# A change to a kernel

A Trainium2 kernel in Tile. Each change is traced through the code before it is run; then its result is given, and at the end why.

## The inputs

From the reference program:

~~~python
D_MODEL = 1024
BATCH = 1
SEQ = 512
DEPTH = 1
NSA_HEADS = 8
NSA_HEAD_DIM = 64
NSA_KV_GROUPS = 2
NSA_WIDTH = NSA_HEADS * NSA_HEAD_DIM
NSA_KV_WIDTH = NSA_KV_GROUPS * NSA_HEAD_DIM
CMP_LEN = 32
CMP_STRIDE = 16
CMP_HIDDEN = 256
SLC_BLOCK = 64
SLC_TOPK = 16
WINDOW = 512
QUERY_BLOCK = 64
BIG = 1e9
SSD_HEADS = 8
SSD_HEAD_DIM = 64
SSD_WIDTH = SSD_HEADS * SSD_HEAD_DIM
SSD_GROUPS = 2
SSD_STATE = 128
SSD_CONV = 4
SSD_CHUNK = 128
DT_MIN = 0.001
DT_MAX = 0.1
MEM_LEN = 256
XA_HEADS = 4
XA_HEAD_DIM = 128
XA_WIDTH = XA_HEADS * XA_HEAD_DIM
MIX_WIDTH = NSA_WIDTH + SSD_WIDTH + XA_WIDTH
ROPE_THETA = 500000.0
ROPE_DIM = NSA_HEAD_DIM // 4
POS_OFFSET_MAX = 1024
EPS = 1e-6
kernel_name = "hymba_nsa_ssd_memory_layer"
_first_inputs = setup_inputs
_narrow_inputs = setup_inputs
~~~

The reference program's inputs, by name, type and shape:

~~~text
x: float32 [1, 512, 1024]
mem: float32 [1, 256, 1024]
positions: int32 [1, 512]
g_in: float32 [1, 1024]
w_in: float32 [1, 1024, 4384]
cmp_pos_k: float32 [1, 32, 64]
w_cmp1_k: float32 [1, 2048, 256]
w_cmp2_k: float32 [1, 256, 64]
cmp_pos_v: float32 [1, 32, 64]
w_cmp1_v: float32 [1, 2048, 256]
w_cmp2_v: float32 [1, 256, 64]
conv_w: float32 [1, 4, 1024]
conv_b: float32 [1, 1024]
dt_bias: float32 [1, 8]
a_log: float32 [1, 8]
d_skip: float32 [1, 8]
g_ssd_norm: float32 [1, 512]
g_mem: float32 [1, 1024]
w_mem_kv: float32 [1, 1024, 1024]
w_out: float32 [1, 1536, 1024]
g_final: float32 [1024]
~~~

## The kernel

This version passes the check below. Parts that the changes do not touch are left out, as marked.

~~~python
import math
from contextlib import ExitStack
import numpy as np
import concourse.bass as bass
import concourse.tile as tile
from concourse import mybir
from concourse._compat import with_exitstack
F32 = mybir.dt.float32
F32R = mybir.dt.float32r
I32 = mybir.dt.int32
AF = mybir.ActivationFunctionType
OP = mybir.AluOpType
AX = mybir.AxisListType
P = 128
S = 512
NT = 4
D = 1024
KT = 8
# ... lines 19 to 21 left out
QA, KC, VC, KS, VS, KW, VW, GL, GA, ZZ, XB, DT, QX, GX = (
    0, 512, 640, 768, 896, 1024, 1152, 1280, 1304, 1816, 2328, 3352, 3360, 3872)
INV = (1.0, 0.1939227432012558, 0.03760603070259094, 0.007292664609849453,
       0.0014142135623842478, 0.00027424818836152554, 5.3182957344688475e-05, 1.0313385246263351e-05)
C_ID, C_CAUS, C_TRI, C_MT, C_CADD, C_CMUL, C_II, C_INV, C_SGN, C_END = (
    0, 128, 256, 384, 512, 640, 768, 830, 831, 832)
# ... lines 28 to 34 stand in the diff
    c[:, C_ID:C_ID + P] = r == k
    c[:, C_CAUS:C_CAUS + P] = np.where(k <= r, 0.0, NEG)
    c[:, C_TRI:C_TRI + P] = r <= k
    c[:, C_MT:C_MT + P] = np.where(k >= r, 0.0, NEG)
# ... lines 39 to 54 left out
def hymba_kernel(ctx: ExitStack, tc: tile.TileContext, A, out, dbg=None):
    nc = tc.nc
    V, SC, G, T, SY = nc.vector, nc.scalar, nc.gpsimd, nc.tensor, nc.sync
    PS = bass.MemoryType.PSUM
    cp = ctx.enter_context(tc.tile_pool(name="consts", bufs=1))
# ... lines 60 to 65 stand in the diff
        if dbg is not None and name in dbg:
            SY.dma_start(dbg[name], ap)
    def split(src, hi, lo, on_act=True, lo_eng=None):
        if on_act:
            SC.activation(hi, src, AF.Copy)
        else:
            V.tensor_copy(hi, src)
        (lo_eng or V).tensor_tensor(lo, src, f(hi), op=OP.subtract)
# ... lines 74 to 80 left out
    cst = cp.tile([P, C_END], F32, name="cst")
# ... lines 82 to 90 left out
    ident = cst[:, C_ID:C_ID + P]
    caus = cst[:, C_CAUS:C_CAUS + P]
    def chunk(src, n):
        st = wp.tile([P, WMAX], F32, name="wst", tag="wst", bufs=2)
        SY.dma_start(st[:, :n], src)
        hi = wp.tile([P, WMAX], F32R, name="whi", tag="whi", bufs=3)
        lo = wp.tile([P, WMAX], F32R, name="wlo", tag="wlo", bufs=3)
# ... lines 98 to 102 left out
    half = cp.tile([P, 1], F32, name="mhalf")
    V.memset(half, -0.5)
    def rstd_of(ss, n, name):
        r = kp.tile([P, 1], F32, name=name, tag="rstd", bufs=6)
        V.tensor_scalar(r, ss, 1.0 / n, EPS, op0=OP.mult, op1=OP.add)
        r2 = kp.tile([P, 1], F32, name=name, tag="rstd", bufs=6)
        G.tensor_tensor(r2, r, half, op=OP.pow)
# ... lines 110 to 121 stand in the diff
        for b in range(2):
            SC.activation(h[:, 4 * b:4 * b + 4], ps[:, 4 * b:4 * b + 4], AF.Copy)
            V.tensor_tensor(l[:, 4 * b:4 * b + 4], ps[:, 4 * b:4 * b + 4], f(h[:, 4 * b:4 * b + 4]), op=OP.subtract)
    xh = cp.tile([P, KT, S], F32R, name="xh")
    xl = cp.tile([P, KT, S], F32R, name="xl")
    for i in range(NT):
        norm_turn(xt[i], gin, xh, xl, i * P)
# ... lines 129 to 137 left out
    V.tensor_scalar(kk, kk, MAGIC, None, op0=OP.subtract)
# ... lines 139 to 141 left out
    for c in (c1, c2, c3):
        V.scalar_tensor_tensor(ang, kk, -c, ang, op0=OP.mult, op1=OP.add)
    lim = 3.1415925
    V.tensor_scalar(ang, ang, lim, -lim, op0=OP.min, op1=OP.max)
    SC.activation(rs, ang, AF.Sin, scale=cst[:, C_SGN:C_SGN + 1])
    SC.activation(rc, ang, AF.Sin, scale=0.5)
    V.tensor_tensor(rc, rc, rc, op=OP.mult)
# ... lines 149 to 168 stand in the diff
        V.tensor_tensor(qr, ps, rc, op=OP.mult)
        G.tensor_tensor(sw, sw, rs, op=OP.mult)
        G.tensor_tensor(qr, qr, sw, op=OP.add)
        return qr
# ... lines 173 to 180 stand in the diff
            for r in range(2):
                SC.activation(a[64 * r:64 * r + 64, g], pv[64 * g:64 * g + 64, :, r], AF.Copy)
        fs = kp.tile([P, 16, 2, 62], F32R, name="fs", tag="m8", bufs=M8)
        for g in range(2):
            av = bass.AP(tensor=a.tensor, offset=a[:, g].offset, ap=[a.ap[0], [1, 16], [8, 31]])
            ft = kp.tile([P, 16, 31], F32, name="ft", tag="t2", bufs=T2)
            G.tensor_tensor(ft, av, prm[:, pcol:pcol + 16].unsqueeze(2).to_broadcast([P, 16, 31]), op=OP.add)
            h, l = fs[:, :, 0, 31 * g:31 * g + 31], fs[:, :, 1, 31 * g:31 * g + 31]
            V.tensor_copy(h, ft)
            V.tensor_tensor(l, ft, f(h), op=OP.subtract)
        return fs
    def compress_mlp(fs, wname):
        ph = pp.tile([P, 256], F32, name="ph", tag="pj", bufs=2)
        n = 0
        for c in range(4):
            hi, lo = chunk(A[wname][c], D)
            hi = hi.rearrange("p (j c) -> p j c", j=4)
            lo = lo.rearrange("p (j c) -> p j c", j=4)
            for jj in range(4):
                st = fs[:, 4 * c + jj].rearrange("p a b -> p (a b)")
# ... lines 201 to 268 stand in the diff
        for i in range(NT):
            ps = pp.tile([P, 280], F32, name="pjv", tag="pj", bufs=2)
            n = 0
            for k in range(KT):
                hi, lo = (w.rearrange("p (k c) -> p k c", c=280)[:, k % 3] for w in vch[k // 3])
# ... lines 274 to 320 stand in the diff
        SC.activation(pc, pc, AF.Exp)
        G.tensor_tensor(pc, pc, cm(C_CMUL), op=OP.mult)
# ... lines 323 to 390 stand in the diff
            hi, lo = chunk(A["wmk"][t], D)
            hi = hi.rearrange("p (k c) -> p k c", k=KT)
            lo = lo.rearrange("p (k c) -> p k c", k=KT)
            ps = pp.tile([P, MEM], F32, name="pjm", tag="pj", bufs=2)
            n = 0
            for k in range(KT):
# ... lines 397 to 402 stand in the diff
        for hf in range(2):
            ch = [chunk(A["wmv"][2 * hf + c], D) for c in range(2)]
            for m in range(2):
                ps = pp.tile([P, 256], F32, name="pjm", tag="pj", bufs=2)
                n = 0
                for k in range(KT):
                    hi, lo = (w.rearrange("p (k c) -> p k c", k=4)[:, k % 4] for w in ch[k // 4])
# ... lines 410 to 426 stand in the diff
            qs = slice(i * P, (i + 1) * P)
            for m, (a, b) in enumerate(((qh, kmh), (qh, kml), (ql, kmh))):
                T.matmul(s[:, i], lhsT=a[:, qs], rhs=b[:, h], start=m == 0, stop=m == 2)
        nm = kp.tile([P, 3, NT], F32, name="xnm", tag="xnm", bufs=2)
        V.tensor_reduce(nm[:, 0], s, axis=AX.X, op=OP.max)
        V.tensor_scalar(nm[:, 0], nm[:, 0], -scale, None, op0=OP.mult)
        p = kp.tile([P, NT, MEM], F32, name="xp", tag="b4", bufs=B4)
        for i in range(NT):
# ... lines 435 to 452 stand in the diff
        w = [kp.tile([P, NT, 8], F32, name="dw", tag="dw", bufs=6) for _ in range(5)]
        def bc(c):
            return prm[:, c:c + 8].unsqueeze(1).to_broadcast([P, NT, 8])
        V.tensor_tensor(w[0], dtr, bc(P_DTB), op=OP.add)
        V.tensor_scalar(w[1], w[0], -1.0, None, op0=OP.mult)
        V.tensor_tensor(w[1], w[0], w[1], op=OP.min)
        SC.activation(w[1], w[1], AF.Exp)
        V.tensor_scalar(w[2], w[1], 2.0, None, op0=OP.add)
        V.reciprocal(w[2], w[2])
        V.tensor_tensor(w[1], w[1], w[2], op=OP.mult)
        V.tensor_tensor(w[2], w[1], w[1], op=OP.mult)
# ... lines 464 to 466 left out
        V.scalar_tensor_tensor(w[3], w[3], 1.0, w[1], op0=OP.add, op1=OP.mult)
        V.tensor_scalar(w[3], w[3], 2.0, None, op0=OP.mult)
        V.scalar_tensor_tensor(dt, w[0], 0.0, w[3], op0=OP.max, op1=OP.add)
        dump("dt", dt)
        ea = kp.tile([P, 8], F32, name="ea", tag="dw", bufs=6)
        SC.activation(ea, prm[:, P_AL:P_AL + 8], AF.Exp)
        V.scalar_tensor_tensor(w[4], dt, -1.0, ea.unsqueeze(1).to_broadcast([P, NT, 8]), op0=OP.mult, op1=OP.mult)
        ps = pp.tile([P, 32], F32, name="pcs_", tag="pj", bufs=2)
        T.matmul(ps, lhsT=cst[:, C_TRI:C_TRI + P], rhs=w[4].rearrange("p a b -> p (a b)"), start=True, stop=True)
        acs = cp.tile([P, NT, 8], F32, name="acs")
# ... lines 477 to 483 stand in the diff
        eal = cp.tile([P, NT, 8], F32, name="eal")
        SC.activation(eal, acs, AF.Exp)
        lastb = cp.tile([P, NT, 8], F32, name="lastb")
        SY.dma_start(lastb, bass.AP(tensor=arow.tensor, offset=arow.offset + P - 1, ap=[[0, P], [8 * P, NT], [P, 8]]))
        dout = kp.tile([P, NT, 8], F32, name="dout", tag="dw", bufs=6)
        V.tensor_tensor(dout, lastb, acs, op=OP.subtract)
        SC.activation(dout, dout, AF.Exp)
        dtd = cp.tile([P, NT, 8], F32, name="dtd")
        V.tensor_tensor(dtd, dt, dout, op=OP.mult)
        dec = cp.tile([P, NT, 8], F32, name="dec")
# ... lines 494 to 500 stand in the diff
            SD["cw"] = cw
            SD["xs"] = kp.tile([P, NT, S], F32, name="xstok", tag="m8", bufs=M8)
            SD["bc"] = kp.tile([P, 4, S], F32, name="bct", tag="m8", bufs=M8)
            SD["bt"] = kp.tile([P, 2, 3, P], F32, name="btok", tag="b4", bufs=B4)
        cw = SD["cw"]
        acc = kp.tile([P, S], F32, name="cacc", tag="t2", bufs=T2)
        SC.activation(acc, ps, AF.Identity, scale=cw[:, 24 + t:25 + t], bias=cw[:, 32 + t:33 + t])
        for k in range(3):
            sh = 3 - k
            V.scalar_tensor_tensor(acc[:, sh:], ps[:, :S - sh], cw[:, 8 * k + t:8 * k + t + 1], acc[:, sh:],
                                   op0=OP.mult, op1=OP.add)
        th = kp.tile([P, S], F32, name="th2", tag="t2", bufs=T2)
        SC.activation(th, acc, AF.Tanh)
        if t < 4:
            u = kp.tile([P, S], F32, name="xst", tag="t2", bufs=T2)
        else:
            u = SD["bc"][:, t - 4]
            SD["b" if t < 6 else "c", t % 2] = u
        V.scalar_tensor_tensor(u, th, 1.0, acc, op0=OP.add, op1=OP.mult)
        if t < 4:
            pt = pp.tile([P, NT, P], F32, name="pxs", tag="pt", bufs=1)
            for c in range(NT):
                T.transpose(pt[:, c], u[:, c * P:(c + 1) * P], ident)
            SC.activation(SD["xs"][:, :, t * P:(t + 1) * P], pt, AF.Copy)
        elif t < 6:
            pt = pp.tile([P, NT, P], F32, name="pxs", tag="pt", bufs=1)
            for c in range(3):
# ... lines 528 to 534 stand in the diff
        w_ = 264 if hf == 0 else 256
        kc_ = 3 if hf == 0 else 4
        ch = [chunk(A[f"wz{hf}"][c][:, :min(kc_, KT - kc_ * c) * w_], min(kc_, KT - kc_ * c) * w_) for c in range(3 - hf)]
        for i in range(NT):
            ps = pp.tile([P, w_], F32, name="pjz", tag="pj", bufs=2)
            n = 0
            for k in range(KT):
                hi, lo = (w.rearrange("p (k c) -> p k c", c=w_)[:, k % kc_] for w in ch[k // kc_])
# ... lines 543 to 548 stand in the diff
    def hb(col):
# ... lines 550 to 560 stand in the diff
        ar = SD["arow"]
        SY.dma_start(R, bass.AP(tensor=ar.tensor, offset=ar.offset + c * 8 * P, ap=[[0, P], [P, 8], [1, P]]))
        V.tensor_tensor(R, R, SD["acs"][:, c].unsqueeze(2).to_broadcast([P, 8, P]), op=OP.subtract)
        G.tensor_tensor(R, R, cst[:, C_MT:C_MT + P].unsqueeze(1).to_broadcast([P, 8, P]), op=OP.add)
        SC.activation(R, R, AF.Exp)
        pcb = pp.tile([P, 2, P], F32, name="pcb", tag="pt", bufs=1)
        for g in range(2):
            T.matmul(pcb[:, g], lhsT=SD["b", g][:, cs], rhs=SD["c", g][:, cs], start=True, stop=True)
        for g in range(2):
            V.tensor_tensor(R[:, 4 * g:4 * g + 4], R[:, 4 * g:4 * g + 4],
# ... lines 571 to 576 stand in the diff
        y = kp.tile([P, S], F32, name="y", tag="t2", bufs=T2)
        G.tensor_tensor(h3(y), h3(xs), hb(prm[:, P_DS:P_DS + 8]), op=OP.mult)
        if c:
            for g in range(2):
                T.matmul(py[:, 1, 256 * g:256 * g + 256], lhsT=SD["c", g][:, cs],
                         rhs=SD["prev"][:, 256 * g:256 * g + 256], start=True, stop=True)
            yo = kp.tile([P, S], F32, name="yo", tag="t2", bufs=T2)
# ... lines 584 to 589 stand in the diff
            pst = pp.tile([P, S], F32, name="pst", tag="pt", bufs=1)
            for g in range(2):
                T.matmul(pst[:, 256 * g:256 * g + 256], lhsT=SD["bt"][:, g, c], rhs=xdd[:, 256 * g:256 * g + 256],
                         start=True, stop=True)
            new = kp.tile([P, S], F32, name="prev", tag="prev", bufs=2)
            if c == 0:
                SC.activation(new, pst, AF.Copy)
            else:
# ... lines 598 to 603 stand in the diff
        SC.activation(sq, y, AF.Square, scale=0.5, accum_out=ss)
# ... lines 605 to 614 stand in the diff
        SY.dma_start(gf, A["g_fin"].partition_broadcast(P))
        for i in range(NT):
            load_x(i)
        p0, p1 = (pp.tile([P, 2, S], F32, name="po2", tag="s", bufs=2) for _ in range(2))
        p2, p3 = (pp.tile([P, S], F32, name="po2", tag="pj", bufs=2) for _ in range(2))
        p4 = pp.tile([P, S], F32, name="po2", tag="pt", bufs=1)
        p5 = pp.tile([P, S], F32, name="po2", tag="po", bufs=1)
        ps = [(p0[:, 0], p0[:, 1]), (p1[:, 0], p1[:, 1]), (p2, p3), (p4, p5)]
# ... lines 623 to 631 stand in the diff
            for m, (x, w) in enumerate(((oh, hi), (oh, lo), (ol, hi))):
                for h in range(2):
                    T.matmul(ps[i][h], lhsT=x[:, q], rhs=w[:, h * S:h * S + S], start=n == 0 and m == 0,
                             stop=n == 11 and m == 2)
        for n, k in enumerate(order[:10]):
# ... lines 637 to 640 left out
        for i in range(NT):
# ... lines 642 to 644 left out
            for h in range(2):
                V.tensor_tensor(x[:, h * S:h * S + S], x[:, h * S:h * S + S], ps[i][h], op=OP.add)
            ss = kp.tile([P, 1], F32, name="ss", tag="ss", bufs=4)
            o = kp.tile([P, D], F32, name="ot", tag="b4", bufs=B4)
            SC.activation(o, x, AF.Square, accum_out=ss)
# ... lines 650 to 674 stand in the diff
DCOLS += [(XB + P * t, P) for t in range(8)] + [(QX + P * t, P) for t in range(4)]
DCOLS += [(GX + P * t, P) for t in range(4)]
def layout(inputs):
    f32 = np.float32
# ... lines 679 to 717 left out
def kernel(**inputs):
# ... lines 719 to 721 left out
    arrays, args = {}, {}
    for name, a in layout(inputs).items():
        arrays[f"in_{name}"] = a
        args[name] = nc.dram_tensor(f"in_{name}", a.shape, mybir.dt.from_np(a.dtype), kind="ExternalInput").ap()
# ... lines 726 to 730 left out
~~~

## The check

Each version is built for the chip and then run in the instruction-level simulator with its race detector on. The run must end, and the outputs must be finite and agree with the reference within bounds. A version can fail by a data race, a semaphore race, a deadlock, NaN or inf, wrong values, a read of memory that it has not written, or a refusal by the build. The simulator fills memory that was never written with NaN and refuses most reads of bytes that still belong to an earlier tile. Tile gives a tile its slot at its first write; tiles of one tag take their slots in the order in which the code first writes them, while other ready work may be reordered; a deadlock over slots is found when the kernel is built. The race detector takes semaphore waits and drains, with what follows from them, as order. Queue order serves between TensorE's matmuls and transposes, except in the row-tile case below; on another engine it does not order a compute instruction's write after an earlier compute instruction's read, whatever the distance. It also counts as data races, when nothing orders them, two engines on one PSUM bank and 32-partition quadrant, reads included; two matmuls from different row tiles of one tiling mode into one bank and quadrant; and two Pool instructions in which different Q7 cores both read or both write the same 16 partitions, the cores being counted from each operand's start partition. A wait on an engine's compute instruction covers its earlier compute instructions. Most reads of SBUF or PSUM bytes last written under another tensor's name are refused, padding included.

## Change 1, to the kernel above

~~~diff
--- before.py
+++ after.py
@@ -28,7 +28,7 @@
 P_CW, P_CB, P_DTB, P_AL, P_DS, P_PK, P_PV, P_W2K, P_W2V, P_GS, P_END = (
     0, 32, 40, 48, 56, 64, 80, 96, 224, 352, 356)
 WMAX = 1024
-B4, T2, M8, QB = 5, 6, 5, 6
+B4, T2, M8, QB = 5, 6, 8, 6
 def shape_constants():
     c = np.zeros((P, C_END), np.float32)
     r, k = np.arange(P)[:, None], np.arange(P)[None, :]
@@ -60,6 +60,7 @@
     wp = ctx.enter_context(tc.tile_pool(name="weights", bufs=4))
     kp = ctx.enter_context(tc.tile_pool(name="work", bufs=2))
     pp = ctx.enter_context(tc.tile_pool(name="psum", bufs=1, space=PS))
+    ctx.enter_context(tc.manual_schedule())
     def f(ap):
         return ap.bitcast(F32)
     def dump(name, ap):
@@ -110,12 +111,11 @@
         return r2
     def norm_turn(src, grow, hi, lo, col):
         ss = kp.tile([P, 1], F32, name="ss", tag="ss", bufs=4)
-        xn = kp.tile([P, D], F32, name="xn", tag="b4", bufs=B4)
-        SC.activation(xn, src, AF.Square, accum_out=ss)
+        ps = pp.tile([P, KT, P], F32, name="pturn", tag="s", bufs=2)
+        SC.activation(ps.rearrange("p k c -> p (k c)"), src, AF.Square, accum_out=ss)
         r = rstd_of(ss, D, "rx")
         xn2 = kp.tile([P, D], F32, name="xn", tag="b4", bufs=B4)
         V.scalar_tensor_tensor(xn2, src, r, grow, op0=OP.mult, op1=OP.mult)
-        ps = pp.tile([P, KT, P], F32, name="pturn", tag="s", bufs=2)
         for k in range(KT):
             T.transpose(ps[:, k], xn2[:, k * P:(k + 1) * P], ident)
         h, l = hi[:, :, col:col + P], lo[:, :, col:col + P]
@@ -149,20 +149,18 @@
     V.tensor_scalar(rc, rc, -2.0, 1.0, op0=OP.mult, op1=OP.add)
     dump("rc", rc)
     dump("rs", rs)
-    def passes(hi_a, lo_a, hi_b, lo_b):
-        return ((hi_a, hi_b), (hi_a, lo_b), (lo_a, hi_b))
-    def proj_d(idx, ps=None):
+    done = set()
+    def proj_d(idx):
         hi, lo = chunk(A["wd"][idx], D)
         hi = hi.rearrange("p (k c) -> p k c", k=KT)
         lo = lo.rearrange("p (k c) -> p k c", k=KT)
         ps = pp.tile([P, S], F32, name="pj", tag="pj", bufs=2)
-        n = 0
         for k in range(KT):
-            for w, x in ((hi, xh), (lo, xh), (hi, xl)):
-                T.matmul(ps, lhsT=w[:, k], rhs=x[:, k], start=n == 0, stop=n == 3 * KT - 1)
-                n += 1
+            for m, (w, x) in enumerate(((hi, xh), (lo, xh), (hi, xl))):
+                T.matmul(ps, lhsT=w[:, k], rhs=x[:, k], start=k == 0 and m == 0, stop=k == KT - 1 and m == 2)
+            yield 0.65
         return ps
-    def rotate(ps, shape, cc, ss_, name):
+    def rotate(ps):
         sw = kp.tile([P, S], F32, name="sw", tag="t2", bufs=T2)
         qr = kp.tile([P, S], F32, name="qr", tag="t2", bufs=T2)
         V.stream_shuffle(sw, ps, SWAP)
@@ -173,8 +171,8 @@
     dtiles = {}
     for n_, (c0, w) in enumerate(DCOLS):
         dtiles[c0] = n_
-    def compress_in(c0, pcol, name):
-        ps = proj_d(dtiles[c0])
+    def compress_in(c0, pcol):
+        ps = yield from proj_d(dtiles[c0])
         a = kp.tile([P, 2, 256], F32, name="cin", tag="t2", bufs=T2)
         pv = ps.rearrange("p (u r) -> p u r", r=2)
         for g in range(2):
@@ -201,68 +199,74 @@
                 for w in (hi, lo):
                     T.matmul(ph[:124], lhsT=st, rhs=w[:, jj], start=n == 0, stop=n == 31)
                     n += 1
-        hs = kp.tile([P, 256], F32, name="hs", tag="t1", bufs=4)
+            yield 0.87
+        hs = kp.tile([P, 256], F32, name="hs", tag="t1", bufs=3)
         SC.activation(hs[:124], ph[:124], AF.Copy)
         pt = pp.tile([P, 2, 62], F32, name="pht", tag="pj", bufs=2)
         for m in range(2):
             T.matmul(pt[:, m], lhsT=hs[:124, m * P:(m + 1) * P], rhs=cst[:124, C_II:C_II + 62], start=True, stop=True)
-        th = kp.tile([P, 2, 62], F32, name="th", tag="t1", bufs=4)
+        th = kp.tile([P, 2, 62], F32, name="th", tag="t1", bufs=3)
         SC.activation(th, pt, AF.Tanh, scale=0.5)
-        ht = kp.tile([P, 2, 62], F32, name="ht", tag="t1", bufs=4)
+        ht = kp.tile([P, 2, 62], F32, name="ht", tag="t1", bufs=3)
         V.scalar_tensor_tensor(ht, th, 1.0, pt, op0=OP.add, op1=OP.mult)
         return ht
     AT = {}
-    def keys():
+    def keys_c():
         kcs = cp.tile([P, 2, 2, 32], F32R, name="kcs")
         V.memset(f(kcs), 0.0)
-        vcs = cp.tile([64, 2, P], F32R, name="vcs")
-        V.memset(f(vcs), 0.0)
-        fsk = compress_in(KC, P_PK, "k")
-        ht = compress_mlp(fsk, "w1k")
+        fsk = yield from compress_in(KC, P_PK)
+        yield from z_half(1)
+        ht = yield from compress_mlp(fsk, "w1k")
         pk = pp.tile([P, 62], F32, name="pk", tag="pj", bufs=2)
         for m in range(2):
             T.matmul(pk[:64], lhsT=prm[:, P_W2K + 64 * m:P_W2K + 64 * m + 64], rhs=ht[:, m], start=m == 0, stop=m == 1)
-        kc = kp.tile([64, 2, 31], F32, name="kc", tag="t1", bufs=4)
+        kc = kp.tile([64, 2, 31], F32, name="kc", tag="t1", bufs=3)
         SC.activation(kc.rearrange("p a b -> p (a b)"), pk[:64], AF.Copy, scale=0.5)
-        ksw = kp.tile([64, 2, 31], F32, name="ksw", tag="t1", bufs=4)
+        ksw = kp.tile([64, 2, 31], F32, name="ksw", tag="t1", bufs=3)
         V.stream_shuffle(ksw, kc, SWAP)
         cb_ = rc[0:64, 31::16].unsqueeze(1).to_broadcast([64, 2, 31])
         sb_ = rs[0:64, 31::16].unsqueeze(1).to_broadcast([64, 2, 31])
         V.tensor_tensor(kc, kc, cb_, op=OP.mult)
         V.tensor_tensor(ksw, ksw, sb_, op=OP.mult)
         V.tensor_tensor(kc, kc, ksw, op=OP.add)
-        dump("kc", kc)
         V.tensor_copy(kcs[0:64, :, 0, 0:31], kc)
         V.tensor_tensor(kcs[0:64, :, 1, 0:31], kc, f(kcs[0:64, :, 0, 0:31]), op=OP.subtract)
         V.tensor_copy(kcs[64:128, :, 1, 0:31], f(kcs[0:64, :, 0, 0:31]))
         V.tensor_copy(kcs[64:128, :, 0, 0:31], f(kcs[0:64, :, 1, 0:31]))
-        fsv = compress_in(VC, P_PV, "v")
-        ht = compress_mlp(fsv, "w1v")
+        AT["kcs"] = kcs
+    def values_c():
+        vcs = cp.tile([64, 2, P], F32R, name="vcs")
+        V.memset(f(vcs), 0.0)
+        fsv = yield from compress_in(VC, P_PV)
+        yield from q_tile(0)
+        ht = yield from compress_mlp(fsv, "w1v")
         for g in range(2):
             pv = pp.tile([P, 64], F32, name="pv", tag="pj", bufs=2)
             for m in range(2):
                 T.matmul(pv[:31], lhsT=ht[:, m, 31 * g:31 * g + 31], rhs=prm[:, P_W2V + 64 * m:P_W2V + 64 * m + 64],
                          start=m == 0, stop=m == 1)
-            vc = kp.tile([32, 64], F32, name="vc", tag="t1", bufs=4)
+            vc = kp.tile([32, 64], F32, name="vc", tag="t1", bufs=3)
             SC.activation(vc[:31], pv[:31], AF.Copy, scale=0.5)
             V.tensor_copy(vcs[0:31, g, 0:64], vc[:31])
             V.tensor_tensor(vcs[0:31, g, 64:128], vc[:31], f(vcs[0:31, g, 0:64]), op=OP.subtract)
             V.tensor_copy(vcs[32:64, g], f(vcs[0:32, g]))
-        dump("vcs", f(vcs))
-        kst = [kp.tile([P, 2, NT, 2, P], F32R, name=f"kst{g}", tag="m8", bufs=M8) for g in range(2)]
-        ksA = [k[:, 0] for k in kst]
-        ksB = [k[:, 1] for k in kst]
-        for b, c0 in ((0, KS), (1, KW)):
-            kr = rotate(proj_d(dtiles[c0]), None, None, None, "k")
-            dump(f"kr{b}", kr)
-            krv = kr.rearrange("p (j c) -> p j c", j=NT)
-            for g in range(2):
-                r, o = 64 * g, 64 - 64 * g
-                X, Y = (ksA[g], ksB[g]) if g == 0 else (ksB[g], ksA[g])
-                SC.activation(X[r:r + 64, :, b], krv[r:r + 64], AF.Copy)
-                V.tensor_tensor(Y[r:r + 64, :, b], krv[r:r + 64], f(X[r:r + 64, :, b]), op=OP.subtract)
-                SC.activation(Y[o:o + 64, :, b], f(X[r:r + 64, :, b]), AF.Copy)
-                V.tensor_copy(X[o:o + 64, :, b], f(Y[r:r + 64, :, b]))
+        AT["vcs"] = vcs
+    def keys(b, c0):
+        if b == 0:
+            kst = [kp.tile([P, 2, NT, 2, P], F32R, name=f"kst{g}", tag="m8", bufs=M8) for g in range(2)]
+            AT["ksA"] = [k[:, 0] for k in kst]
+            AT["ksB"] = [k[:, 1] for k in kst]
+        ksA, ksB = AT["ksA"], AT["ksB"]
+        kr = rotate((yield from proj_d(dtiles[c0])))
+        krv = kr.rearrange("p (j c) -> p j c", j=NT)
+        for g in range(2):
+            r, o = 64 * g, 64 - 64 * g
+            X, Y = (ksA[g], ksB[g]) if g == 0 else (ksB[g], ksA[g])
+            SC.activation(X[r:r + 64, :, b], krv[r:r + 64], AF.Copy)
+            V.tensor_tensor(Y[r:r + 64, :, b], krv[r:r + 64], f(X[r:r + 64, :, b]), op=OP.subtract)
+            SC.activation(Y[o:o + 64, :, b], f(X[r:r + 64, :, b]), AF.Copy)
+            V.tensor_copy(X[o:o + 64, :, b], f(Y[r:r + 64, :, b]))
+    def values():
         vst = kp.tile([P, NT, 2, 2, P], F32R, name="vst", tag="m8", bufs=M8)
         gate = cp.tile([P, NT, 24], F32, name="gate")
         vch = [chunk(A["wv"][c][:, :840 if c < 2 else 560], 840 if c < 2 else 560) for c in range(3)]
@@ -274,47 +278,49 @@
                 for x, w in ((xh, hi), (xh, lo), (xl, hi)):
                     T.matmul(ps, lhsT=x[:, k, i * P:(i + 1) * P], rhs=w, start=n == 0, stop=n == 23)
                     n += 1
+                yield 0.36
             src = ps[:, 0:256].rearrange("p (a c) -> p a c", a=4)
             vv = vst[:, i].rearrange("p b g c -> p (b g) c")
             SC.activation(vv[:, :, 0:64], src, AF.Copy)
             V.tensor_tensor(vv[:, :, 64:128], src, f(vv[:, :, 0:64]), op=OP.subtract)
             SC.activation(gate[:, i], ps[:, 256:280], AF.Tanh, scale=0.5)
         V.tensor_scalar(gate, gate, 1.0, 0.5, op0=OP.add, op1=OP.mult)
-        dump("gate", gate)
-        AT.update(kcs=kcs, vcs=vcs, ksA=ksA, ksB=ksB, vst=vst, gate=gate)
+        AT.update(vst=vst, gate=gate)
     def silu2(ps, dst, w=S):
         th = kp.tile([P, S], F32, name="th2", tag="t2", bufs=T2)
         SC.activation(th[:, :w], ps, AF.Tanh, scale=0.5)
         V.scalar_tensor_tensor(dst, th[:, :w], 1.0, ps, op0=OP.add, op1=OP.mult)
     qst, gat = {}, {}
     def q_tile(t):
-        qr = rotate(proj_d(dtiles[QA + P * t]), None, None, None, "q")
+        qr = rotate((yield from proj_d(dtiles[QA + P * t])))
         for e in range(2):
             q = kp.tile([P, S], F32R, name="qst", tag="qst", bufs=QB)
             qst[2 * t + e] = q
             r, o = 64 * e, 64 - 64 * e
             SC.activation(q[r:r + 64], qr[r:r + 64], AF.Copy, scale=0.125)
             V.scalar_tensor_tensor(q[o:o + 64], qr[r:r + 64], 0.125, f(q[r:r + 64]), op0=OP.mult, op1=OP.subtract)
+        done.add(("q", t))
     def ga_tile(t):
-        ps = proj_d(dtiles[GA + P * t])
+        ps = yield from proj_d(dtiles[GA + P * t])
         gat[t] = kp.tile([P, S], F32, name="gat", tag="qst", bufs=QB)
         silu2(ps, gat[t])
-    OT = {}
-    oall = cp.tile([P, 12, S], F32, name="oall")
-    def unit(g, i):
-        n = i + 1
-        kcs, vcs, ksA, ksB, vst, gate = (AT[k] for k in ("kcs", "vcs", "ksA", "ksB", "vst", "gate"))
-        qs = slice(i * P, n * P)
-        sc = pp.tile([P, 4, 32], F32, name="sc", tag="pt", bufs=1)
-        for e in range(4):
-            for ab in range(2):
-                T.matmul(sc[:, e], lhsT=qst[4 * g + e][:, qs], rhs=kcs[:, g, ab], start=ab == 0, stop=ab == 1)
-        pc = kp.tile([P, 4, 32], F32, name="pc", tag="pc", bufs=1)
-        st = kp.tile([P, 4, 4], F32, name="st", tag="st", bufs=2)
+        done.add(("ga", t))
+    O = {}
+    def cmp_soft(t):
+        g = t // 2
+        kcs, gate = AT["kcs"], AT["gate"]
+        sc = pp.tile([P, NT, 2, 32], F32, name="sc", tag="pt", bufs=1)
+        for i in range(NT):
+            for e in range(2):
+                for ab in range(2):
+                    T.matmul(sc[:, i, e], lhsT=qst[2 * t + e][:, i * P:(i + 1) * P], rhs=kcs[:, g, ab],
+                             start=ab == 0, stop=ab == 1)
+        pc = kp.tile([P, NT, 2, 32], F32, name="pc", tag="pc", bufs=1)
+        st = kp.tile([P, 4, NT, 2], F32, name="st", tag="st", bufs=2)
         def b4(col):
-            return col.unsqueeze(2).to_broadcast([P, 4, 32])
+            return col.unsqueeze(3).to_broadcast([P, NT, 2, 32])
         def cm(c):
-            return cst[:, c + 32 * i:c + 32 * i + 32].unsqueeze(1).to_broadcast([P, 4, 32])
+            return cst[:, c:c + P].rearrange("p (i n) -> p i n", i=NT).unsqueeze(2).to_broadcast([P, NT, 2, 32])
         V.tensor_tensor(pc, sc, cm(C_CADD), op=OP.add)
         V.tensor_reduce(st[:, 0], pc, axis=AX.X, op=OP.max)
         V.tensor_tensor(pc, pc, b4(st[:, 0]), op=OP.subtract)
@@ -323,68 +329,107 @@
         V.tensor_reduce(st[:, 1], pc, axis=AX.X, op=OP.add)
         V.tensor_scalar(st[:, 1], st[:, 1], 1e-30, None, op0=OP.max)
         V.reciprocal(st[:, 2], st[:, 1])
-        V.tensor_tensor(st[:, 3], st[:, 2], gate[:, i, 12 * g:12 * g + 12:3], op=OP.mult)
+        V.tensor_tensor(st[:, 3], st[:, 2], gate[:, :, 6 * t:6 * t + 6:3], op=OP.mult)
         G.tensor_tensor(pc, pc, b4(st[:, 3]), op=OP.mult)
-        ptc = pp.tile([P, 4, P], F32, name="ptc", tag="pt", bufs=1)
-        for e in range(4):
-            T.transpose(ptc[0:32, e], pc[:, e], ident)
-        pcs = kp.tile([64, 4, P], F32R, name="pcs", tag="pcs", bufs=1)
+        return pc
+    def cmp_turn(pc):
+        ptc = pp.tile([P, NT, 2, P], F32, name="ptc", tag="s", bufs=2)
+        for i in range(NT):
+            for e in range(2):
+                T.transpose(ptc[0:32, i, e], pc[:, i, e], ident)
+        pcs = kp.tile([64, NT, 2, P], F32R, name="pcs", tag="pcs", bufs=1)
         SC.activation(pcs[0:32], ptc[0:32], AF.Copy)
         V.tensor_tensor(pcs[32:64], ptc[0:32], f(pcs[0:32]), op=OP.subtract)
-        po = pp.tile([P, 4, P], F32, name="po", tag="po", bufs=1)
-        T.matmul(po, lhsT=vcs[:, g], rhs=pcs, start=True, stop=False)
-        ex = []
-        for e in range(4):
-            h = 4 * g + e
-            s = pp.tile([P, NT, 2, P], F32, name="sc2", tag="s", bufs=2)
-            for j0 in range(0, n, 2):
-                j1 = min(n, j0 + 2)
-                for m, kk_ in enumerate((ksA[g], ksB[g])):
-                    T.matmul(s[:, j0:j1], lhsT=qst[h][:, qs], rhs=kk_[:, j0:j1], start=m == 0, stop=m == 1)
-            V.tensor_tensor(s[:, i], s[:, i], caus.unsqueeze(1).to_broadcast([P, 2, P]), op=OP.add)
-            nm = kp.tile([P, 2], F32, name="nm", tag="nm", bufs=8)
-            V.tensor_reduce(nm, s[:, :n].rearrange("p j b k -> p b j k"), axis=AX.XY, op=OP.max, negate=True)
-            p = kp.tile([P, NT, 2, P], F32, name="pr", tag="b4", bufs=B4)
-            rsum = kp.tile([P, 2], F32, name="rsum", tag="nm", bufs=8)
+        return pcs
+    def soft(t, i, e):
+        g, h, n = t // 2, 2 * t + e, i + 1
+        gate = AT["gate"]
+        s = pp.tile([P, NT, 2, P], F32, name="sc2", tag="s", bufs=2)
+        for j0 in range(0, n, 2):
+            j1 = min(n, j0 + 2)
+            for m, kk_ in enumerate((AT["ksA"][g], AT["ksB"][g])):
+                T.matmul(s[:, j0:j1], lhsT=qst[h][:, i * P:(i + 1) * P], rhs=kk_[:, j0:j1], start=m == 0, stop=m == 1)
+        V.tensor_tensor(s[:, i], s[:, i], caus.unsqueeze(1).to_broadcast([P, 2, P]), op=OP.add)
+        nm = kp.tile([P, 2], F32, name="nm", tag="nm", bufs=8)
+        V.tensor_reduce(nm, s[:, :n].rearrange("p j b k -> p b j k"), axis=AX.XY, op=OP.max, negate=True)
+        p = kp.tile([P, NT, 2, P], F32, name="pr", tag="b4", bufs=B4)
+        rsum = kp.tile([P, 2], F32, name="rsum", tag="nm", bufs=8)
+        for b in range(2):
+            SC.activation(p[:, :n, b], s[:, :n, b], AF.Exp, bias=nm[:, b:b + 1], accum_out=rsum[:, b:b + 1])
+        rr = kp.tile([P, 2], F32, name="rr", tag="nm", bufs=8)
+        V.tensor_scalar(rsum, rsum, 1e-30, None, op0=OP.max)
+        V.reciprocal(rr, rsum)
+        for b in range(2):
+            c = 3 * h + 1 + b
+            G.tensor_scalar(p[:, :n, b], p[:, :n, b], rr[:, b:b + 1], gate[:, i, c:c + 1], op0=OP.mult, op1=OP.mult)
+        return p
+    def apply(t, i, ps2, pcs):
+        g, n = t // 2, i + 1
+        vst, vcs = AT["vst"], AT["vcs"]
+        if i % 2 == 0:
+            O["po"] = pp.tile([P, 2, 2, P], F32, name="po", tag="po", bufs=1)
+        po = O["po"][:, i % 2]
+        T.matmul(po, lhsT=vcs[:, g], rhs=pcs[:, i], start=True, stop=False)
+        for j in range(n):
+            pt = pp.tile([P, 2, 2, P], F32, name="pt", tag="pt", bufs=1)
             for b in range(2):
-                SC.activation(p[:, :n, b], s[:, :n, b], AF.Exp, bias=nm[:, b:b + 1], accum_out=rsum[:, b:b + 1])
-            rr = kp.tile([P, 2], F32, name="rr", tag="nm", bufs=8)
-            V.tensor_scalar(rsum, rsum, 1e-30, None, op0=OP.max)
-            V.reciprocal(rr, rsum)
+                for e in range(2):
+                    T.transpose(pt[:, b, e], ps2[e][:, j, b], ident)
+            pth = kp.tile([P, 2, 2, P], F32R, name="pth", tag="pth", bufs=2)
+            ptl = kp.tile([P, 2, 2, P], F32R, name="ptl", tag="ptl", bufs=2)
+            split(pt, pth, ptl)
+            yield 0.44
             for b in range(2):
-                c = 3 * h + 1 + b
-                G.tensor_scalar(p[:, :n, b], p[:, :n, b], rr[:, b:b + 1], gate[:, i, c:c + 1], op0=OP.mult, op1=OP.mult)
-            ex.append(p)
-        for j in range(n):
-            for b in range(2):
-                pt = pp.tile([P, 4, P], F32, name="pt", tag="pt", bufs=1)
-                for e in range(4):
-                    T.transpose(pt[:, e], ex[e][:, j, b], ident)
-                pth = kp.tile([P, 4, P], F32R, name="pth", tag="pth", bufs=3)
-                ptl = kp.tile([P, 4, P], F32R, name="ptl", tag="ptl", bufs=3)
-                split(pt, pth, ptl)
                 for w in (pth, ptl):
-                    T.matmul(po, lhsT=vst[:, j, b, g], rhs=w, start=False,
-                             stop=(j == n - 1 and b == 1 and w is ptl))
-        o2 = kp.tile([P, 2, 2, P], F32, name="o2", tag="t2", bufs=T2)
-        pov = po.rearrange("p (t e) q -> p e t q", e=2)
-        SC.activation(o2[0:64, 0], pov[64:128, 0], AF.Copy)
-        SC.activation(o2[64:128, 0], pov[64:128, 1], AF.Copy)
-        SC.activation(o2[64:128, 1], pov[0:64, 1], AF.Copy)
-        V.tensor_tensor(o2[0:64, 0], o2[0:64, 0], pov[0:64, 0], op=OP.add)
-        V.tensor_tensor(o2[64:128, 0], o2[64:128, 0], o2[64:128, 1], op=OP.add)
-        for t in range(2):
-            tt = 2 * g + t
-            V.scalar_tensor_tensor(oall[:, tt, qs], o2[:, 0, t], 0.5, gat[tt][:, qs], op0=OP.mult, op1=OP.mult)
+                    T.matmul(po, lhsT=vst[:, j, b, g], rhs=w[:, b], start=False, stop=(j == n - 1 and b == 1 and w is ptl))
+            yield 0.44
+        if i % 2:
+            pov = O["po"]
+            o2 = kp.tile([P, 2, 2, P], F32, name="o2", tag="t2", bufs=T2)
+            SC.activation(o2[0:64, 0], pov[64:128, :, 0], AF.Copy)
+            SC.activation(o2[64:128, 0], pov[64:128, :, 1], AF.Copy)
+            SC.activation(o2[64:128, 1], pov[0:64, :, 1], AF.Copy)
+            V.tensor_tensor(o2[0:64, 0], o2[0:64, 0], pov[0:64, :, 0], op=OP.add)
+            V.tensor_tensor(o2[64:128, 0], o2[64:128, 0], o2[64:128, 1], op=OP.add)
+            c = slice((i - 1) * P, (i + 1) * P)
+            V.scalar_tensor_tensor(O["a"][:, t, c].rearrange("p (a b) -> p a b", a=2), o2[:, 0], 0.5,
+                                   gat[t][:, c].rearrange("p (a b) -> p a b", a=2), op0=OP.mult, op1=OP.mult)
+    def attention():
+        O["a"] = kp.tile([P, 4, S], F32, name="oa", tag="m8", bufs=M8)
+        prev = iter(())
+        for t in range(4):
+            yield ("q", t)
+            pc = cmp_soft(t)
+            yield 0.8
+            for _ in range(3):
+                c = next(prev, None)
+                if c:
+                    yield c
+            pcs = cmp_turn(pc)
+            yield 0.5
+            for i in range(NT):
+                ps2 = []
+                for e in range(2):
+                    ps2.append(soft(t, i, e))
+                    yield 0.22 * (i + 1)
+                    for _ in range(2 if e == 0 and i else 1):
+                        c = next(prev, None)
+                        if c:
+                            yield c
+                yield from prev
+                yield ("ga", t)
+                prev = apply(t, i, ps2, pcs)
+        yield from prev
     def mem_kv():
         gm = kp.tile([P, D], F32, name="grow", tag="b4", bufs=B4)
-        SY.dma_start(gm, A["g_mem"].partition_broadcast(P))
+        nc.scalar.dma_start(gm, A["g_mem"].partition_broadcast(P))
         mt = kp.tile([P, 2, D], F32, name="mt", tag="m8", bufs=M8)
         mh = kp.tile([P, KT, MEM], F32R, name="mh", tag="m8", bufs=M8)
         ml = kp.tile([P, KT, MEM], F32R, name="ml", tag="m8", bufs=M8)
         for m in range(2):
-            SY.dma_start(mt[:, m], A["mem"][m * P:(m + 1) * P])
+            nc.scalar.dma_start(mt[:, m], A["mem"][m * P:(m + 1) * P])
             norm_turn(mt[:, m], gm, mh, ml, m * P)
+            yield 0.9
         km = kp.tile([P, 2, 4, MEM], F32R, name="km", tag="m8", bufs=M8)
         kmh, kml = km[:, 0], km[:, 1]
         for t in range(4):
@@ -397,6 +442,7 @@
                 for w, x in ((hi, mh), (lo, mh), (hi, ml)):
                     T.matmul(ps, lhsT=w[:, k], rhs=x[:, k], start=n == 0, stop=n == 23)
                     n += 1
+                yield 0.33
             split(ps, kmh[:, t], kml[:, t])
         vm = kp.tile([P, 2, 2, S], F32R, name="vm", tag="m8", bufs=M8)
         vmh, vml = vm[:, 0], vm[:, 1]
@@ -410,17 +456,18 @@
                     for x, w in ((mh, hi), (mh, lo), (ml, hi)):
                         T.matmul(ps, lhsT=x[:, k, m * P:(m + 1) * P], rhs=w, start=n == 0, stop=n == 23)
                         n += 1
+                    yield 0.33
                 split(ps, vmh[:, m, hf * 256:hf * 256 + 256], vml[:, m, hf * 256:hf * 256 + 256])
-        return kmh, kml, vmh, vml
-    def xa_head(h, kv):
-        kmh, kml, vmh, vml = kv
+        AT["mem"] = (kmh, kml, vmh, vml)
+    def xa_scores(h):
+        kmh, kml, vmh, vml = AT["mem"]
         scale = 128.0 ** -0.5
-        ps = proj_d(dtiles[QX + P * h])
-        qh = kp.tile([P, S], F32R, name="xqh", tag="pth", bufs=3)
-        ql = kp.tile([P, S], F32R, name="xql", tag="ptl", bufs=3)
+        ps = yield from proj_d(dtiles[QX + P * h])
+        qh = kp.tile([P, S], F32R, name="xqh", tag="pth", bufs=2)
+        ql = kp.tile([P, S], F32R, name="xql", tag="ptl", bufs=2)
         split(ps, qh, ql)
-        ps = proj_d(dtiles[GX + P * h])
-        gx = kp.tile([P, S], F32, name="gxt", tag="t2", bufs=T2)
+        ps = yield from proj_d(dtiles[GX + P * h])
+        gx = kp.tile([P, S], F32, name="gxt", tag="gx", bufs=1)
         silu2(ps, gx)
         s = pp.tile([P, NT, MEM], F32, name="xs", tag="s", bufs=2)
         for i in range(NT):
@@ -435,18 +482,25 @@
             SC.activation(p[:, i], s[:, i], AF.Exp, bias=nm[:, 0, i:i + 1], scale=scale, accum_out=nm[:, 1, i:i + 1])
         V.reciprocal(nm[:, 2], nm[:, 1])
         G.tensor_tensor(p, p, nm[:, 2].unsqueeze(2).to_broadcast([P, NT, MEM]), op=OP.mult)
-        po = pp.tile([P, S], F32, name="xo", tag="po", bufs=1)
+        yield 1.3
+        return p, gx
+    def xa_apply(h, p, gx):
+        kmh, kml, vmh, vml = AT["mem"]
+        if h == 0:
+            O["x"] = kp.tile([P, 4, S], F32, name="ox", tag="m8", bufs=M8)
+        po = pp.tile([P, S], F32, name="xo", tag="pj", bufs=2)
         for m in range(2):
             pt = pp.tile([P, NT, P], F32, name="xpt", tag="pt", bufs=1)
             for i in range(NT):
                 T.transpose(pt[:, i], p[:, i, m * P:(m + 1) * P], ident)
-            pth = kp.tile([P, NT, P], F32R, name="pth", tag="pth", bufs=3)
-            ptl = kp.tile([P, NT, P], F32R, name="ptl", tag="ptl", bufs=3)
+            pth = kp.tile([P, NT, P], F32R, name="pth", tag="pth", bufs=2)
+            ptl = kp.tile([P, NT, P], F32R, name="ptl", tag="ptl", bufs=2)
             split(pt, pth, ptl)
             vs = slice(h * P, (h + 1) * P)
             for q, (a, b) in enumerate(((vmh, pth), (vml, pth), (vmh, ptl))):
                 T.matmul(po, lhsT=a[:, m, vs], rhs=b, start=m == 0 and q == 0, stop=m == 1 and q == 2)
-        V.scalar_tensor_tensor(oall[:, 8 + h], po, 0.5, gx, op0=OP.mult, op1=OP.mult)
+            yield 0.65
+        V.scalar_tensor_tensor(O["x"][:, h], po, 0.5, gx, op0=OP.mult, op1=OP.mult)
     SD = {}
     def ssd_dt():
         dt = cp.tile([P, NT, 8], F32, name="dt")
@@ -477,7 +531,7 @@
         V.tensor_copy(acs.rearrange("p a b -> p (a b)"), ps)
         pt = pp.tile([P, P], F32, name="pact", tag="pj", bufs=2)
         T.transpose(pt[:32], acs.rearrange("p a b -> p (a b)"), ident)
-        at = kp.tile([32, P], F32, name="at", tag="t1", bufs=4)
+        at = kp.tile([32, P], F32, name="at", tag="t1", bufs=3)
         SC.activation(at, pt[:32], AF.Copy)
         arow = nc.dram_tensor("a_rows", (32, P), F32).ap()
         SY.dma_start(arow, at)
@@ -494,7 +548,7 @@
         SC.activation(dec, lastb, AF.Exp)
         SD.update(dt=dt, acs=acs, arow=arow, eal=eal, dtd=dtd, dec=dec)
     def ssd_xbc(t):
-        ps = proj_d(dtiles[XB + P * t])
+        ps = yield from proj_d(dtiles[XB + P * t])
         if t == 0:
             cw = cp.tile([P, 40], F32, name="cwh")
             V.tensor_scalar(cw, prm[:, P_CW:P_CW + 40], 0.5, None, op0=OP.mult)
@@ -528,7 +582,7 @@
                 T.transpose(pt[:, c], u[:, c * P:(c + 1) * P], ident)
             SC.activation(SD["bt"][:, t - 4], pt[:, 0:3], AF.Copy)
     dtr = cp.tile([P, NT, 8], F32, name="dtr")
-    def ssd_z(hf):
+    def z_half(hf):
         if hf == 0:
             SD["z2"] = kp.tile([P, NT, S], F32, name="z2", tag="m8", bufs=M8)
         z2 = SD["z2"]
@@ -543,6 +597,7 @@
                 for x, w in ((xh, hi), (xh, lo), (xl, hi)):
                     T.matmul(ps, lhsT=x[:, k, i * P:(i + 1) * P], rhs=w, start=n == 0, stop=n == 23)
                     n += 1
+                yield 0.33
             silu2(ps[:, :256], z2[:, i, hf * 256:hf * 256 + 256], 256)
             if hf == 0:
                 V.tensor_copy(dtr[:, i], ps[:, 256:264])
@@ -550,11 +605,12 @@
         return col.unsqueeze(2).to_broadcast([P, 8, 64])
     def h3(ap):
         return ap.rearrange("p (h d) -> p h d", h=8)
-    def ssd_chunk(c):
+    def ssd_decay(c):
         if c == 0:
             gs = cp.tile([P, 4], F32, name="gssd")
             V.tensor_scalar(gs, prm[:, P_GS:P_GS + 4], 0.5, None, op0=OP.mult)
             SD["g"] = gs
+            O["b"] = kp.tile([P, 4, S], F32, name="ob", tag="m8", bufs=M8)
         cs = slice(c * P, (c + 1) * P)
         xs = SD["xs"][:, c]
         R = kp.tile([P, 8, P], F32, name="R", tag="b4", bufs=B4)
@@ -571,6 +627,11 @@
                             pcb[:, g].unsqueeze(1).to_broadcast([P, 4, P]), op=OP.mult)
         xdt = kp.tile([P, S], F32, name="xdt", tag="t2", bufs=T2)
         G.tensor_tensor(h3(xdt), h3(xs), hb(SD["dt"][:, c]), op=OP.mult)
+        SD["R", c], SD["xdt", c] = R, xdt
+        yield 0.44
+    def ssd_mix(c):
+        cs = slice(c * P, (c + 1) * P)
+        xs, R, xdt = SD["xs"][:, c], SD["R", c], SD["xdt", c]
         py = pp.tile([P, 2, S], F32, name="py", tag="s", bufs=2)
         for h in range(8):
             T.matmul(py[:, 0, 64 * h:64 * h + 64], lhsT=R[:, h], rhs=xdt[:, 64 * h:64 * h + 64], start=True, stop=True)
@@ -584,6 +645,7 @@
             V.tensor_tensor(h3(yo), h3(py[:, 1]), hb(SD["eal"][:, c]), op=OP.mult)
             G.tensor_tensor(y, y, yo, op=OP.add)
         V.tensor_tensor(y, y, py[:, 0], op=OP.add)
+        yield 2.6
         if c < 3:
             xdd = kp.tile([P, S], F32, name="xdd", tag="t2", bufs=T2)
             G.tensor_tensor(h3(xdd), h3(xs), hb(SD["dtd"][:, c]), op=OP.mult)
@@ -598,6 +660,7 @@
                 G.tensor_tensor(h3(new), h3(SD["prev"]), hb(SD["dec"][:, c]), op=OP.mult)
                 V.tensor_tensor(new, new, pst, op=OP.add)
             SD["prev"] = new
+            yield 0.9
         G.tensor_tensor(y, y, SD["z2"][:, c], op=OP.mult)
         ss = kp.tile([P, 1], F32, name="ss", tag="ss", bufs=4)
         sq = kp.tile([P, S], F32, name="sq", tag="t2", bufs=T2)
@@ -605,10 +668,14 @@
         r = rstd_of(ss, S, "ry")
         yn = kp.tile([P, S], F32, name="yn", tag="t2", bufs=T2)
         V.tensor_scalar(yn, y, r, None, op0=OP.mult)
+        SD["yn", c] = yn
+    def ssd_out(c):
+        cs = slice(c * P, (c + 1) * P)
         pt = pp.tile([P, 4, P], F32, name="pyt", tag="pt", bufs=1)
         for t in range(4):
-            T.transpose(pt[:, t], yn[:, t * P:(t + 1) * P], ident)
-        V.tensor_tensor(oall[:, 4:8, cs], pt, SD["g"].unsqueeze(2).to_broadcast([P, 4, P]), op=OP.mult)
+            T.transpose(pt[:, t], SD["yn", c][:, t * P:(t + 1) * P], ident)
+        V.tensor_tensor(O["b"][:, :, cs], pt, SD["g"].unsqueeze(2).to_broadcast([P, 4, P]), op=OP.mult)
+        yield 0.44
     def out_proj():
         xt.clear()
         gf = kp.tile([P, D], F32, name="grow", tag="b4", bufs=B4)
@@ -623,9 +690,9 @@
         order = [4, 5, 6, 7, 8, 9, 10, 11, 0, 1, 2, 3]
         def part(k):
             hi, lo = chunk(A["wo"][k], D)
-            oh = kp.tile([P, S], F32R, name="oh", tag="pth", bufs=3)
-            ol = kp.tile([P, S], F32R, name="ol", tag="ptl", bufs=3)
-            split(oall[:, k], oh, ol, on_act=False)
+            oh = kp.tile([P, S], F32R, name="oh", tag="pth", bufs=2)
+            ol = kp.tile([P, S], F32R, name="ol", tag="ptl", bufs=2)
+            split(O["abx"[k // 4]][:, k % 4], oh, ol, on_act=False)
             return hi, lo, oh, ol
         def mm(i, n, hi, lo, oh, ol):
             q = slice(i * P, (i + 1) * P)
@@ -650,25 +717,60 @@
             r = rstd_of(ss, D, "rf")
             V.scalar_tensor_tensor(x, x, r, gf, op0=OP.mult, op1=OP.mult)
             SY.dma_start(out[i * P:(i + 1) * P], x)
-    kv = mem_kv()
-    ssd_z(0)
-    ssd_dt()
-    for t in range(8):
-        ssd_xbc(t)
-    ssd_z(1)
-    for c in range(NT):
-        ssd_chunk(c)
-    keys()
-    for g in range(2):
-        for t in range(2):
-            q_tile(2 * g + t)
-        for t in range(2):
-            ga_tile(2 * g + t)
-        for i in range(NT):
-            unit(g, i)
-    for h in range(4):
-        xa_head(h, kv)
-    dump("oall", oall)
+    def weave(a, b, ca, cb):
+        pa = pb = 0.0
+        a_on = b_on = True
+        while a_on or b_on:
+            if a_on and (not b_on or pa * cb <= pb * ca):
+                c = next(a, None)
+                if c is None:
+                    a_on = False
+                elif isinstance(c, tuple):
+                    while c not in done:
+                        d = next(b)
+                        pb += 0.0 if isinstance(d, tuple) else d
+                else:
+                    pa += c
+            else:
+                c = next(b, None)
+                if c is None:
+                    b_on = False
+                else:
+                    pb += c
+        return pa, pb
+    def chain(*gens):
+        for g in gens:
+            yield from g
+    def call(fn, *args):
+        fn(*args)
+        yield 0.1
+    for _ in chain(z_half(0), call(ssd_dt), *(ssd_xbc(t) for t in range(4))):
+        pass
+    for _ in chain(mem_kv(), *(ssd_xbc(t) for t in range(4, 8))):
+        pass
+    def ssd():
+        yield from ssd_decay(0)
+        for c in range(NT):
+            if c < 3:
+                yield from ssd_decay(c + 1)
+            yield from ssd_mix(c)
+            if c:
+                yield from ssd_out(c - 1)
+        yield from ssd_out(3)
+    W0 = weave(ssd(), chain(keys_c(), values_c(), keys(0, KS), keys(1, KW), values()), 18.0, 58.0)
+    def xa():
+        for t in range(4):
+            if t:
+                yield from q_tile(t)
+            yield from ga_tile(t)
+            if t == 0:
+                st = yield from xa_scores(0)
+            else:
+                yield from xa_apply(t - 1, *st)
+                st = yield from xa_scores(t)
+        yield from xa_apply(3, *st)
+    W1 = weave(attention(), xa(), 62.0, 92.0)
+    print("weave", W0, W1)
     out_proj()
 DCOLS = [(c, P) for c in (KC, VC, KS, KW)]
 DCOLS += [(QA + P * t, P) for t in range(4)] + [(GA + P * t, P) for t in range(4)]
~~~

### Trace

1. Hunks in order.
- M8 5→8.
- `tc.manual_schedule()` is entered after the pools.
- `norm_turn` squares into the `s` PSUM tile instead of an SBUF `b4` tile.
- `proj_d`, `compress_in` and `compress_mlp` become generators; t1 goes 4→3.
- `keys` is split into `keys_c`, `values_c`, `keys` and `values`.
- `unit` (per g,i, four heads) becomes `cmp_soft` and `cmp_turn` (per t, two heads), `soft` (per t,i, one head) and `apply` (per t,i, two heads); `po` is shared by an i pair; pth/ptl 3→2.
- `oall` becomes O["a"], O["b"], O["x"] in m8.
- `mem_kv` loads on the scalar queue; `xa_head` is split, with a new tag gx.
- `ssd_chunk` is split into decay, mix, out; `out_proj` reads O.
- `weave` interleaves generators.

2. Space in bytes per partition. m8 slots are 8192, so +24576; `oall` (12·512·4) gives −24576. pth and ptl lose 2·2048, t1 loses 1024. Added: gx 2048, pcs 2048, pc 512, st 2·64. The sum is −384. PSUM: s 2×2 banks, pj 2, pt 1, po 1, still 8.

3. Does m8 run out in program order? First writes after the two `x` tiles, which `norm_turn` has read: z2 1, xs 2, then `mem_kv` mt, mh, ml, km, vm, which is 7, then bc at `ssd_xbc(4)`, 8. W0 starts with z2, xs, km, vm, bc: 5.

4. W0 in numbers. Chain b: fs(k) is written at pb 5.2; `z_half(1)` adds 10.56; the mlp ends at 19.24. fs(v) is written at 24.44 and its mlp ends at 33.12. kst0/kst1 are written at 38.32; vst after KW at 43.52+8·0.36=46.4. Chain a runs when pa·58 <= pb·18. `ssd_out(0)` starts at pa 8.32, pb about 26.8, so ob makes 7 with fs(v). At 38.32 fs is finished: z2, xs, bc, km, vm, ob, kst0, kst1 are exactly 8.

5. vst would be the ninth. `ssd_mix(3)` starts from pa 13.14 (0.88+3.5+0.44+3.5+0.44+0.44+3.5+0.44), so at pb 42.34. Before its first yield it makes the last reads of xs (`h3(xs)`) and of bc (`lhsT=SD["c", g]...`, with pcb earlier). That precedes 46.4, so vst finds z2, km, vm, ob, kst0, kst1 live and is seventh. In W1: km, vm, ob, three key/value tiles, O["a"], O["x"], again 8, z2 having been read by then.

6. Is z2's second half written before `G.tensor_tensor(y, y, SD["z2"][:, c]...)`? c=0 reads from pa 4.38, pb 14.1. `z_half(1)` writes i=0 at 5.2+2.64=7.84; all four by 15.76, while c=1 reads at pa 8.32, pb 26.8. The writer stands earlier in the code each time.

7. qst has 6 slots. Order: q0 pair, gat0, q1 pair, gat1 fill all 6; the q2 pair needs the q0 pair freed. In `xa`, q2 is written at pb 45.5 (5.2+11.7+10.4+1.3+11.7+5.2). The last q0 read, `soft(0,3,1)`, is issued from pa 8.34, pb about 12.4. If attention reaches ("q",2) at pa 25.5 first, b is pulled forward with t=0 already issued. ("ga",0) pulls b only to 5.85, ("q",1) to 22.75. gat2 takes gat0's slot, last read in `apply(0,3)` during t=1. The `while c not in done` loops end, since each tile is added by b.

8. b4 has 5 slots. `soft` for both e is issued while prev holds two pr tiles: 4, plus one xp kept from `xa_scores` to `xa_apply`: 5. `yield from prev` finishes the older pair before the next i. In W0 bt and two R make 3; bt's last read is in mix(2).

9. pth/ptl with 2 slots. Across a yield, `apply` holds one pth (split, yield, matmuls), and `xa_scores` holds xqh across the GX projection. `xa_apply` issues its matmuls before yielding. Two at most, and apply's next pth follows the matmuls of the last.

10. pcs and pc have one slot. Could `cmp_turn(t+1)` overwrite pcs before `apply(t,3)` reads it? That read is the `T.matmul(po, ...rhs=pcs[:, i]` issued at the generator's first step, and `for _ in range(3): c = next(prev, None)` stands before `cmp_turn`. Closed. gx: apply(t−1) reads it before scores(t) writes it. t1: hs, th, ht fill 3; kc takes hs's slot after its matmul. t2: at a yield in W0 xdt(c), xdt(c+1), yn(c−1) or y plus cin, ft, ft: 6, each freed by earlier code.

11. PSUM tags across yields. `pj`: only one side of each weave uses it. `s`: py is read by `V.tensor_tensor(y, y, py[:, 0]...)` before yield 2.6; scores, sc and ptc are consumed before a yield. `pt` likewise: `split` precedes the yield. `po` is renewed only at even i, after the previous pair's read at odd i, since `yield from prev` drains it. chunk: only chain b calls it, 3 held at most against whi/wlo 3.

12. po accumulation. po[:, 0] and po[:, 1] share a bank. The start matmul at i=1 clears has_written for the bank, not data, as the Trainium skill's PSUM page says; the i=0 group has stopped by then, so its sums survive. Within a group start covers all 256 columns, later matmuls add to the same 256. In i=1: j=0,1 and b=0,1 give stop on the last ptl.

13. Indices. gate `6*t:6*t+6:3` picks columns 3h for h=2t, 2t+1. cm turns 128 columns into four blocks of 32, the old `c + 32*i`. pov[64:128, :, 0] is [64,2,128], matching o2[0:64, 0]; o2[:, 0] rows 0–63 are e=0 and 64–127 e=1, as O["a"][:, t, c] over (i−1)P..(i+1)P wants. pr is read only for j<n, as written. `"abx"[k // 4]` maps 0–3 a, 4–7 b, 8–11 x.

14. Operand legality. The Square writes fp32 into PSUM, a 4-byte dtype ScalarE may write; the transposes then overwrite every byte, ordered through r and the tile. ptc is written on partitions 0–31 and read as `ptc[0:32]`. Pool operands pc, cst, p, rr and gate are all SBUF. `pcs[32:64]` subtracts with one SBUF and one PSUM input. The three free dimensions of cm fit the element-step layout.

15. Weighing. No fault was followed to an end. The riskiest new access is the first write of vst, a ninth m8 tile unless xs and bc are done; the weave puts `ssd_mix(3)`'s first part at 42.34, before 46.4. Residual risk lies in `manual_schedule` and the lines left out. The forecast is that the version passes.

Verdict before the run: it passes the check (chance of passing: 80 in 100).

### Result

The version passed the check.

## Why change 1 passed

A near version deadlocked:

~~~text
DeadlockException: Deadlock detected!
Tile wst_2797 (needed by I-2798, InstDMACopy from kernel.py::96) is waiting for a slot of tag 'wst' (without tag= or offset=, a tile's tag is its name) of pool 'weights' (bufs=2); all of that tag's slots are held by wst_2609, wst_2713.
Tile pt_2513 (needed by I-2514, InstMatmult from kernel.py::377) is waiting for a slot of tag 'pt' (without tag= or offset=, a tile's tag is its name) of pool 'psum' (bufs=1); all of that tag's slots are held by xpt_2491.
If the tiles on a line above must be live at the same time, raise bufs= for their tag or give some of them another tag.
  line 831, in kernel: with tile.TileContext(nc) as tc:
~~~

From that version to this one:

~~~diff
--- before.py
+++ after.py
@@ -475,5 +475,4 @@
             for m, (a, b) in enumerate(((qh, kmh), (qh, kml), (ql, kmh))):
                 T.matmul(s[:, i], lhsT=a[:, qs], rhs=b[:, h], start=m == 0, stop=m == 2)
-            yield 0.33
         nm = kp.tile([P, 3, NT], F32, name="xnm", tag="xnm", bufs=2)
         V.tensor_reduce(nm[:, 0], s, axis=AX.X, op=OP.max)
@@ -484,4 +483,5 @@
         V.reciprocal(nm[:, 2], nm[:, 1])
         G.tensor_tensor(p, p, nm[:, 2].unsqueeze(2).to_broadcast([P, NT, MEM]), op=OP.mult)
+        yield 1.3
         return p, gx
     def xa_apply(h, p, gx):
@@ -494,5 +494,4 @@
             for i in range(NT):
                 T.transpose(pt[:, i], p[:, i, m * P:(m + 1) * P], ident)
-            yield 0.44
             pth = kp.tile([P, NT, P], F32R, name="pth", tag="pth", bufs=2)
             ptl = kp.tile([P, NT, P], F32R, name="ptl", tag="ptl", bufs=2)
@@ -637,5 +636,4 @@
         for h in range(8):
             T.matmul(py[:, 0, 64 * h:64 * h + 64], lhsT=R[:, h], rhs=xdt[:, 64 * h:64 * h + 64], start=True, stop=True)
-        yield 1.75
         y = kp.tile([P, S], F32, name="y", tag="t2", bufs=T2)
         G.tensor_tensor(h3(y), h3(xs), hb(prm[:, P_DS:P_DS + 8]), op=OP.mult)
@@ -647,6 +645,6 @@
             V.tensor_tensor(h3(yo), h3(py[:, 1]), hb(SD["eal"][:, c]), op=OP.mult)
             G.tensor_tensor(y, y, yo, op=OP.add)
-            yield 0.9
         V.tensor_tensor(y, y, py[:, 0], op=OP.add)
+        yield 2.6
         if c < 3:
             xdd = kp.tile([P, S], F32, name="xdd", tag="t2", bufs=T2)
~~~

The place that could most easily have broken is the one-slot `pt` tag in the second weave. `attention()` and `xa()` both write it: `sc` and `pt` on one side, `xpt` on the other. A tile of it must therefore be written and read with no `yield` between. In `xa_apply` the transposes into `pt` are followed at once by `split(pt, pth, ptl)`, and the yield comes after the matmuls. In `apply`, `split` also precedes the first `yield 0.44`. `cmp_soft` reads `sc` before its caller yields.

The near version had `yield 0.44` between the `xpt` transposes and their `split`. At that point `weave` could issue attention's next `pt` write, ahead of the read that would free `xpt`. The message shows this state: `pt_2513`, needed by I-2514, waits while `xpt_2491` holds the only slot. Likely the attention instructions, issued first, stand ahead of the `xpt` split on its engines, which closes the circle. The `wst` wait is likely a consequence, weights behind stalled matmuls. Rule: tiles of one tag are first written in code order, as the check says, and a tile's slot is released only after all accesses to that tile. The other moved yields held `s` tiles, which the message does not name.

On a chip. No chip run of this version is shown, and a pass in the simulator leaves that open.

The trace in hindsight. The forecast was right. Step 11 decided it with "`pt` likewise: `split` precedes the yield". Step 15 ranked `vst` in `m8` as riskier; its counts hold when recounted (13.14, 42.34, 46.4, seven tiles live), but the near run broke on `pt`.

False words: step 11 lists "scores, sc and ptc" under `s`, while `cmp_soft` gives `sc` tag `pt`. It is still read by `V.tensor_tensor(pc, sc, ...)` before any yield.

Step 2 recounts to −384. The pass settles the doubts over `m8`, `qst`, `b4`, `pth` and the left-out lines. What `manual_schedule` does was assumed, not printed.

To carry over. When generators that share a one-slot tag are interleaved under `manual_schedule`, check for each tile of that tag that no `yield` falls between its first write and its last read, since the other generator's write of that tag may be issued there, ahead of the read that would free the slot.
